# A change to a kernel

A Trainium2 kernel in Tile. Each change is traced through the code before it is run; then its result is given, and at the end why.

## The inputs

From the reference program:

~~~python
D_MODEL = 1024
BATCH = 1
SEQ = 1024
DEPTH = 2
CTX_LEN = 256
GRID_W = 64
EPS = 1e-6
MIN_FORGET = 1e-20
D_MIX = D_MODEL
HG_HEADS = 4
HG_DIM = 64
HG_WIDTH = HG_HEADS * HG_DIM
HG_CHUNK = 64
MLA_HEADS = 6
MLA_NOPE = 64
MLA_ROPE = 32
MLA_V = 64
MLA_Q_RANK = 256
MLA_KV_RANK = 128
MLA_WIDTH = MLA_HEADS * MLA_V
NA_HEADS = 6
NA_DIM = 64
NA_WIDTH = NA_HEADS * NA_DIM
NA_WIN_R = 8
NA_WIN_C = 16
HG_IN = 5 * HG_WIDTH
MLA_IN = MLA_Q_RANK + MLA_KV_RANK + MLA_ROPE
NA_IN = 3 * NA_WIDTH
D_IN = HG_IN + MLA_IN + NA_IN
ROPE_BASE = 10000.0
Q_BLOCK = 128
N_EXPERTS = 16
EC_CAPACITY = 2
F_EXPERT = 1024
kernel_name = 'hybrid_hgrn2_mla_natten_ec_dit'
_drawn_inputs = setup_inputs
def setup_inputs(seed: int = 0) -> dict:
    key = jax.random.key(seed)
    ks = jax.random.split(key, 22)
    def nrm(k, shape, scale):
        return jax.random.normal(k, shape, jnp.float32) * scale
    return {
        'x': nrm(ks[0], (BATCH, SEQ, D_MODEL), 1.0),
        'c': nrm(ks[1], (BATCH, D_MODEL), 1.0),
        'ctx': nrm(ks[2], (BATCH, CTX_LEN, D_MODEL), 1.0),
        'c_ctx': nrm(ks[3], (D_MODEL,), 1.0),
        'ada_w': nrm(ks[4], (DEPTH, D_MODEL, 6 * D_MODEL), 0.5 * D_MODEL ** -0.5),
        'ada_b': nrm(ks[5], (DEPTH, 6 * D_MODEL), 0.02),
        'norm_mix_g': 1.0 + nrm(ks[6], (DEPTH, D_MODEL), 0.02),
        'norm_ffn_g': 1.0 + nrm(ks[7], (DEPTH, D_MODEL), 0.02),
        'w_in': nrm(ks[8], (DEPTH, D_MODEL, D_IN), D_MODEL ** -0.5),
        'hgrn_lb_logits': nrm(ks[9], (2, DEPTH, HG_WIDTH), 0.1),
        'hgrn_onorm_g': 1.0 + nrm(ks[10], (DEPTH, HG_DIM), 0.02),
        'mla_qnorm_g': 1.0 + nrm(ks[11], (DEPTH, MLA_Q_RANK), 0.02),
        'mla_w_uq': nrm(ks[12], (DEPTH, MLA_Q_RANK, MLA_HEADS * (MLA_NOPE + MLA_ROPE)), MLA_Q_RANK ** -0.5),
        'mla_kvnorm_g': 1.0 + nrm(ks[13], (DEPTH, MLA_KV_RANK), 0.02),
        'mla_w_ukv': nrm(ks[14], (DEPTH, MLA_KV_RANK, MLA_HEADS * (MLA_NOPE + MLA_V)), MLA_KV_RANK ** -0.5),
        'na_rpb': nrm(ks[15], (DEPTH, NA_HEADS, 2 * NA_WIN_R - 1, 2 * NA_WIN_C - 1), 0.1),
        'w_out': nrm(ks[16], (DEPTH, D_MIX, D_MODEL), D_MIX ** -0.5),
        'router_w': nrm(ks[17], (DEPTH, D_MODEL, N_EXPERTS), D_MODEL ** -0.5),
        'exp_w1': nrm(ks[18], (DEPTH, N_EXPERTS, D_MODEL, F_EXPERT), D_MODEL ** -0.5),
        'exp_w3': nrm(ks[19], (DEPTH, N_EXPERTS, D_MODEL, F_EXPERT), D_MODEL ** -0.5),
        'exp_w2': nrm(ks[20], (DEPTH, N_EXPERTS, F_EXPERT, D_MODEL), F_EXPERT ** -0.5),
        'final_norm_g': 1.0 + nrm(ks[21], (D_MODEL,), 0.02),
    }
def setup_inputs(seed=0):
    import zlib
    import numpy as np
    out = dict(_drawn_inputs(seed))
    spreads = {}
    factors = {'ada_b': 2.783,
     'norm_mix_g': 7.059,
     'norm_ffn_g': 5.713,
     'hgrn_lb_logits': 6.769,
     'hgrn_onorm_g': 8.0,
     'mla_qnorm_g': 8.0,
     'mla_kvnorm_g': 8.0,
     'na_rpb': 8.0,
     'final_norm_g': 2.746}
    for name, (base, spread) in spreads.items():
        noise = np.random.default_rng([zlib.crc32(name.encode()), seed]).standard_normal(out[name].shape)
        drawn = base * np.exp(spread * noise) if base else spread * noise
        out[name] = __import__('jax').numpy.asarray(drawn.astype(out[name].dtype))
    for name, factor in factors.items():
        out[name] = (out[name] * factor).astype(out[name].dtype)
    return out
~~~

## The kernel

This version passes the check below. Parts that the changes do not touch are left out, as marked.

~~~python
import numpy as np
from contextlib import ExitStack
import concourse.bass as bass
import concourse.tile as tile
from concourse import mybir
F32 = mybir.dt.float32
F32R = mybir.dt.float32r
BF16 = mybir.dt.bfloat16
I32 = mybir.dt.int32
U32 = mybir.dt.uint32
AF = mybir.ActivationFunctionType
OP = mybir.AluOpType
# ... lines 13 to 18 left out
NT = 10
# ... lines 20 to 23 left out
TOKB = [(0, 512), (512, 512), (1024, 256)]
# ... lines 25 to 113 left out
class Net:
    def __init__(self, tc, I, out, dbg=None):
        self.tc, self.nc, self.I, self.out, self.dbg = tc, tc.nc, I, out, dbg or {}
# ... lines 117 to 120 left out
    def pool(self, name, bufs=1, space=None, side=None):
# ... lines 122 to 196 left out
        nc, I, cn = self.nc, self.I, self.cn
# ... lines 198 to 213 left out
    def ada_steps(self, l, b, wp, nk):
        nc, I = self.nc, self.I
# ... lines 216 to 219 left out
        def load(i):
            wt = []
            for g in range(4):
                t = wp.tile([128, nk, 512], F32, name="adaw", tag=f"w{g}")
                c0 = (4 * b + g) * 512
                nc.sync.dma_start(t, w[i * nk * 128:(i + 1) * nk * 128, c0:c0 + 512].rearrange("(k p) c -> p k c", p=128))
                wt.append(t)
            st["w", i] = wt
        def begin():
# ... lines 229 to 231 left out
            load(0)
        def product(i):
            if i + 1 < 8 // nk:
                load(i + 1)
# ... lines 236 to 271 left out
        return [begin] + [lambda i=i: product(i) for i in range(8 // nk)] + [end]
    def gate_rows(self, pool, n, r, name, g=None):
        nc = self.nc
        sel = pool.tile([128, 128], F32, name="sel", tag="sel", bufs=2)
        if g is None:
            g = pool.tile([128, 1024], F32, name=name)
        for h in range(2):
            b, p = divmod(2 * n + h, 4)
            sel = pool.tile([128, 128], F32, name="sel", tag="sel", bufs=2)
            row = 32 * p + r
            nc.vector.tensor_copy(sel, self.ident[:, row:row + 1].to_broadcast([128, 128]))
            ps = self.wide()
            self.mm(ps, sel, self.mod[self.l, b], True, True)
            nc.scalar.copy(g[:, h * 512:(h + 1) * 512], ps)
        return g
    def norm_rows(self, wk, xt):
        nc = self.nc
        junk = wk.tile([128, 1024], F32, name="junk", tag="tmp", bufs=1)
        ss = self.sm.tile([128, 1], F32, name="ss")
        nc.scalar.activation(junk, xt, AF.Square, accum_out=ss)
        sd = self.sm.tile([128, 1], F32, name="sd")
        nc.scalar.activation(sd, ss, AF.Sqrt, scale=1.0 / D, bias=self.eps)
        rs = self.sm.tile([128, 1], F32, name="rs")
        nc.vector.reciprocal(rs, sd)
        xn = wk.tile([128, 1024], F32, name="xn", tag="xn", bufs=1)
        nc.vector.tensor_scalar(xn, xt, rs, None, op0=OP.mult)
        return xn, rs
    def norm_T(self, wk, hH, hL):
        nc, l = self.nc, self.l
        def load(b):
            xts = []
            for i in range(TOKB[b][1] // 128):
                xt = wk.tile([128, 1024], F32, name="xt", tag="xt", bufs=4)
                nc.sync.dma_start(xt, self.x_src(l, 4 * b + i))
                xts.append(xt)
            return xts
        def rows(xts):
            nt = len(xts)
            ss = self.sm.tile([128, 4], F32, name="ss4")
            rs = self.sm.tile([128, 4], F32, name="rs4")
            xns = []
            for i, xt in enumerate(xts):
                junk = wk.tile([128, 1024], F32, name="junk", tag=f"junk{i % 2}")
                if i % SQV == 1:
                    nc.vector.scalar_tensor_tensor(junk, xt, 1.0, xt, op0=OP.mult, op1=OP.mult, accum_out=ss[:, i:i + 1])
                else:
                    nc.scalar.activation(junk, xt, AF.Square, accum_out=ss[:, i:i + 1])
                if i % 2 == 1:
                    z = slice(i - 1, i + 1)
                    nc.scalar.activation(rs[:, z], ss[:, z], AF.Sqrt, scale=1.0 / D, bias=self.eps)
                    nc.vector.reciprocal(rs[:, z], rs[:, z])
                    for j in (i - 1, i):
                        xn = wk.tile([128, 1024], F32, name="xn", tag="xn", bufs=4)
                        nc.vector.tensor_scalar(xn, xts[j], rs[:, j:j + 1], None, op0=OP.mult)
                        xns.append(xn)
            return xns
        def turn(pt, xns, i, dc):
            nc.tensor.transpose(pt[:, i * 128:(i + 1) * 128], xns[i][:, dc * 128:(dc + 1) * 128], self.ident)
        def put(b, pt, dc):
            n = TOKB[b][1]
            r = 0 if b < 2 else 1
            a, s = self.A[:, 0, r, dc:dc + 1], self.SH[:, 0, r, dc:dc + 1]
            h = wk.tile([128, 512], F32, name="h32", tag="h32", bufs=3)
            nc.scalar.activation(h[:, :n], pt[:, :n], AF.Identity, scale=a, bias=s)
            nc.vector.tensor_copy(hH[b][:, dc], h[:, :n])
            (nc.gpsimd if dc % 4 == 3 else nc.vector).tensor_tensor(
                hL[b][:, dc], h[:, :n], hH[b][:, dc].bitcast(F32), op=OP.subtract)
        def first(xns):
            pts = [self.one() for _ in range(3)] + [self.wide() for _ in range(3)]
            for i in range(4):
                for dc in range(6):
                    turn(pts[dc], xns, i, dc)
            yield
            for dc in range(8):
                if dc >= 6:
                    pt = self.one()
                    for i in range(4):
                        turn(pt, xns, i, dc)
                else:
                    pt = pts[dc]
                put(0, pt, dc)
            yield
        def others(blocks):
            for b, xts in blocks:
                xns = rows(xts)
                yield
                for dc in range(8):
                    pt = self.one()
                    for i in range(len(xns)):
                        turn(pt, xns, i, dc)
                    put(b, pt, dc)
                    yield
        return load, rows, first, others
    def project(self, es):
        nc, l, I = self.nc, self.l, self.I
        hp = es.enter_context(self.pool("hT", side="right"))
        wc, nq = self.wc, self.nq
        nqt = nq * 128
        hH = [hp.tile([128, 8, n], F32R, name=f"hH{b}") for b, (t0, n) in enumerate(TOKB)]
        hL = [hp.tile([128, 8, n], F32R, name=f"hL{b}") for b, (t0, n) in enumerate(TOKB)]
        wr = es.enter_context(self.pool("wraw", bufs=2, side="right"))
        nrm = ExitStack()
        nk = nrm.enter_context(self.pool("norm"))
        load, rows, first, others = self.norm_T(nk, hH, hL)
        nc.scalar.activation(self.sm.tile([128, 1], F32, name="sq0"), self.eps, AF.Sqrt)
        xns = rows(load(0))
        f0 = first(xns)
        next(f0)
        if l == 0:
            with self.pool("ada", bufs=2, side="right") as ap:
                for f in self.ada_steps(0, 0, ap, 2):
                    f()
        wp = es.enter_context(self.pool("wsplit", bufs=5, side="right"))
        st = es.enter_context(self.pool("stage", bufs=3, side="right"))
        w = I["w_in"][l]
        def piece(k0, kn, c0, cn_):
            raw = wr.tile([128, 1024], F32, name="raw", tag="raw")
            H = wp.tile([128, 1024], F32R, name="wH", tag="wH")
            Lo = wp.tile([128, 1024], F32R, name="wL", tag="wL")
            n = kn * cn_
            v = [z[:, :n].rearrange("p (k c) -> p k c", k=kn) for z in (raw, H, Lo)]
            nc.sync.dma_start(v[0], w[k0 * 128:(k0 + kn) * 128, c0:c0 + cn_].rearrange("(k p) c -> p k c", p=128))
            self.split(H[:, :n], Lo[:, :n], raw[:, :n], nc.gpsimd)
            return v[1], v[2]
        def chan(c0, blocks, emit, w=None):
            H, Lo = w or piece(0, 8, c0, 128)
            for b in blocks:
                t0, n = TOKB[b]
                ps = self.wide()
                m = 0
                for k in range(8):
                    for a, h in ((H, hH), (H, hL), (Lo, hH)):
                        self.mm(ps[:, :n], a[:, k], h[b][:, k], m == 0, m == 23)
                        m += 1
                emit(ps[:, :n], slice(t0, t0 + n))
        def tokens(c0, cn_, todo):
            per = 1024 // cn_ if cn_ <= 512 else 1
            per = {256: 4, 416: 2, 384: 2}[cn_]
            ws = [piece(k, per, c0, cn_) for k in range(0, 8, per)]
            for t, lo, emit in todo:
                ps = self.wide()
                b, o = t // 4, (t % 4) * 128
                m = 0
                for k in range(8):
                    H, Lo = ws[k // per]
                    for a, h in ((H, hH), (H, hL), (Lo, hH)):
                        self.mm(ps[:, :cn_ - lo], h[b][:, k, o:o + 128], a[:, k % per, lo:], m == 0, m == 23)
                        m += 1
                emit(t, ps[:, :cn_ - lo])
        allb = (0, 1, 2)
        qb = allb if wc else (0, 1)
        self.naq = self.dr.tile([3, 128, nqt], F32, name=f"naq{l}")
        self.nak = self.dr.tile([3, 128, 1280], F32, name=f"nak{l}")
        self.nav = self.dr.tile([NT, 128, 384], F32, name=f"nav{l}")
        def na_emit(dst, c, sc):
            def emit(ps, ts):
                n = ps.shape[1]
                s = st.tile([128, 512], F32, name="sC", tag="s")
                nc.scalar.mul(s[:, :n], ps, sc)
                nc.scalar.dma_start(dst[c, :, ts], s[:, :n])
            return emit
        na_cols = [(base + 128 * c, bl, na_emit(dst, c, sc)) for c in range(3)
                   for dst, base, bl, sc in ((self.nak, 2080, allb, 1.0), (self.naq, 1696, qb, 0.125))]
        lead = 4
        ws = [piece(0, 8, c0, 128) for c0, _, _ in na_cols[:2]]
        next(f0)
        more = [(1, load(1)), (2, load(2))]
        ahead = others(more)
        for b in allb:
            for i, (c0, bl, emit) in enumerate(na_cols[:lead]):
                if b == 0 and i + 2 < lead:
                    ws.append(piece(0, 8, na_cols[i + 2][0], 128))
                if b in bl:
                    chan(c0, (b,), emit, ws[i])
                for _ in range(5 if b == 0 else 0):
                    next(ahead, None)
        nrm.close()
        P = self.hg_es.enter_context(self.pool("hgrn_in"))
        self.q = P.tile([128, 2, nqt], F32, name="hq")
        self.f = [P.tile([128, 2, 1280], F32, name=f"hf{d}") for d in range(2)]
        self.gd = self.dr.tile([2, 128, nqt], F32, name=f"hgate{l}")
        self.vi = P.tile([128, NT, 256], F32, name="hv")
        if l > 0:
            lb = self.sm.tile([128, 2, 2, DEPTH], F32, name="lb", bufs=1)
            nc.sync.dma_start(lb, I["lbl"])
            mx = self.sm.tile([128, 2, 2], F32, name="lbm", bufs=1)
            nc.vector.tensor_reduce(mx, lb, op=OP.max, axis=AX.X)
            nc.vector.tensor_tensor(lb, lb, mx[:, :, :, None].to_broadcast([128, 2, 2, DEPTH]), op=OP.subtract)
            nc.scalar.activation(lb, lb, AF.Exp)
            nc.vector.tensor_reduce(mx, lb, op=OP.add, axis=AX.X)
            nc.vector.reciprocal(mx, mx)
            nc.vector.tensor_tensor(lb, lb, mx[:, :, :, None].to_broadcast([128, 2, 2, DEPTH]), op=OP.mult)
            self.lb = self.sm.tile([128, 2, 2], F32, name="lbv", bufs=1)
            self.lb1 = self.sm.tile([128, 2, 2], F32, name="lb1", bufs=1)
            nc.vector.tensor_copy(self.lb, lb[:, :, :, 1])
            for i in range(2, l + 1):
                nc.vector.tensor_tensor(self.lb, self.lb, lb[:, :, :, i], op=OP.add)
            nc.vector.tensor_scalar(self.lb1, self.lb, -1.0, 1.0, op0=OP.mult, op1=OP.add)
        for d in range(2):
            for c in range(2):
                def emit(ps, ts, d=d, c=c):
                    fv = self.f[d][:, c, ts]
                    nc.scalar.activation(fv, ps, AF.Sigmoid)
                    if l > 0:
                        nc.vector.tensor_scalar(fv, fv, self.lb1[:, d, c:c + 1], self.lb[:, d, c:c + 1],
                                                op0=OP.mult, op1=OP.add)
                    nc.vector.tensor_scalar(fv, fv, 1e-20, None, op0=OP.max)
                chan(512 + 256 * d + 128 * c, allb, emit)
        for c in range(2):
            chan(128 * c, qb, lambda ps, ts: nc.scalar.mul(self.q[:, c, ts], ps, 0.125))
        tokens(256, 256, [(t, 0, lambda t, ps: nc.vector.tensor_copy(self.vi[:, t], ps)) for t in range(NT)])
        for c in range(2):
            def emit(ps, ts):
                n = ps.shape[1]
                s = st.tile([128, 512], F32, name="sC", tag="s")
                nc.scalar.activation(s[:, :n], ps, AF.Sigmoid)
                nc.vector.tensor_tensor(s[:, :n], s[:, :n], ps, op=OP.mult)
                nc.scalar.dma_start(self.gd[c, :, ts], s[:, :n])
            chan(1024 + 128 * c, qb, emit)
        for c in na_cols[lead:]:
            chan(*c)
        def emit_v(t, ps):
            s = st.tile([128, 512], F32, name="sT", tag="s")
            nc.vector.tensor_copy(s[:, :384], ps)
            nc.scalar.dma_start(self.nav[t], s[:, :384])
        tokens(2464, 384, [(t, 0, emit_v) for t in range(NT)])
        self.cT = self.dr.tile([3, 128, 1280], F32, name=f"cT{l}")
        self.krd = self.dr.tile([32, 1280], F32, name=f"mkr{l}")
        lat = {}
        lp = es.enter_context(self.pool("lat", side="right"))
        cosT = lp.tile([128, 8, 32], F32, name="cosT")
        sinT = lp.tile([128, 8, 32], F32, name="sinT")
        nc.sync.dma_start(cosT, I["cos_tok"])
        nc.sync.dma_start(sinT, I["sin_tok"])
        lg = lp.tile([128, 3], F32, name="lg")
        nc.sync.dma_start(lg[:, 0:2], I["qg"][l])
        nc.sync.dma_start(lg[:, 2:3], I["kg"][l])
        def hv(a):
            return a.rearrange("p (h x k) -> p h x k", h=2, x=2)
        def emit_c(t, ps):
            b, i = divmod(t, 4)
            if i == 0:
                lat[b] = lp.tile([128, 4, 416], F32, name="latn", tag="latn")
            z = lat[b][:, i]
            o = 416 - ps.shape[1]
            junk = lp.tile([128, 256], F32, name="ljunk", tag="ljunk")
            ss = self.sm.tile([128, 2], F32, name="lss")
            for j, (c0, c1, m) in enumerate(((0, 256, 256), (256, 384, 128))):
                if c0 < o:
                    continue
                v = ps[:, c0 - o:c1 - o]
# ... lines 523 to 554 left out
    def hgrn(self):
        nc, l, I = self.nc, self.l, self.I
        with ExitStack() as es:
# ... lines 558 to 574 left out
            def qt_turns():
                while True:
                    yield from qts
            self.qts = qt_turns()
            order = ([8, 9] + list(range(8)), [9, 8] + list(range(7, -1, -1)))
            before = {(d, cur): (o[n - 1] if n else None) for d, o in enumerate(order) for n, cur in enumerate(o)}
# ... lines 581 to 595 left out
            next(live[0])
            next(live[1])
# ... lines 598 to 600 left out
            while live:
                for g in list(live):
# ... lines 603 to 605 left out
                    if next(g, None) is None:
# ... lines 607 to 647 left out
    def hgrn_group(self, wk, t0, nt, masks, St, Aall, Ttot):
# ... lines 649 to 689 left out
        if withq:
            kt = tl("kt", 512, 2)[:, :, :n]
            nc.vector.tensor_tensor(kt, K[0], K[1], op=OP.add)
            qt = next(self.qts)
# ... lines 694 to 701 left out
        for lev in range(HGRN_LEVELS):
# ... lines 703 to 709 left out
            if withq:
                qt = next(self.qts)
# ... lines 712 to 736 left out
            yield True
# ... lines 738 to 749 left out
        yield True
# ... lines 751 to 760 left out
        yield True
# ... lines 762 to 795 left out
    def turns(self, wk, P, keys, pt):
# ... lines 797 to 799 left out
        for gi, i0 in enumerate(range(0, len(keys), 4)):
            def go(gi=gi, i0=i0):
# ... lines 802 to 804 left out
                for i, (_, n) in enumerate(ks):
# ... lines 806 to 842 left out
    def na(self):
        nc, l, I = self.nc, self.l, self.I
        nq = self.nq
        with ExitStack() as es:
# ... lines 847 to 851 left out
            es.enter_context(self.tc.manual_schedule())
            V = one.tile([128, NT, 384], F32, name="naV")
            prep = {}
            def prepare(c, rnd=nc.gpsimd.tensor_copy):
                sp = prep[c] = {}
                def load():
                    for nm, src, n in (("q", self.naq, nq * 128), ("k", self.nak, 1280)):
                        for hh in range(2):
                            raw = rk.tile([128, 1280], F32, name=f"raw{nm}", tag=f"raw{nm}{hh}")
                            for half in range(2):
                                nc.sync.dma_start(raw[64 * half:64 * half + 64, :n], src[c, 64 * hh:64 * hh + 64])
                            sp["raw" + nm, hh] = raw
                    sp["bias"] = []
                    for hh in range(2):
                        b = bk.tile([128, 29 * 64], F32, name="bias", tag=f"bias{hh}")
                        nc.sync.dma_start(b, I["na_bias"][l, 2 * c + hh])
                        sp["bias"].append(b)
# ... lines 869 to 879 left out
                ops = [load]
# ... lines 881 to 887 left out
            def unit(c, t, hh, pr):
# ... lines 889 to 905 left out
                def scores():
# ... lines 907 to 920 left out
                    return [lambda i=i, x=x: span(i, *x) for i, x in enumerate(spans)]
# ... lines 922 to 957 left out
            for c in range(3):
                slot = [None] * per
                if c < 2:
                    for i, f in enumerate(pre[c]):
# ... lines 962 to 965 left out
            for i, f in enumerate(first[len(first) - late:] + [fetch]):
# ... lines 967 to 970 left out
        nc, l, I = self.nc, self.l, self.I
# ... lines 972 to 982 left out
    def mla(self, pre):
        nc, l, I = self.nc, self.l, self.I
# ... lines 985 to 989 left out
        with ExitStack() as es:
# ... lines 991 to 1001 left out
            def prepare(h):
                sp = {}
                def load():
                    Qf, Kf = (raws[h % 2 if len(raws) > 1 else 0].tile([96, 1280], F32, name=x, tag=x) for x in ("Qf", "Kf"))
                    nc.sync.dma_start(Kf[0:64], kd[h])
                    nc.sync.dma_start(Kf[64:96], krd)
                    nc.sync.dma_start(Qf[0:64, :nqt], qd[0][h])
                    nc.sync.dma_start(Qf[64:96, :nqt], qd[1][h])
                    sp["Q"], sp["K"] = Qf, Kf
# ... lines 1011 to 1014 left out
                ops = [load]
# ... lines 1016 to 1025 left out
            def bound(b, hh, i):
# ... lines 1027 to 1033 left out
                for j, (k0, n) in enumerate(cut):
# ... lines 1035 to 1045 left out
            def scores(b, j):
# ... lines 1047 to 1049 left out
                for hh in range(2):
# ... lines 1051 to 1053 left out
                    for m, (k, q) in enumerate(((KH, QH), (KH, QL), (KL, QH))):
# ... lines 1055 to 1093 left out
            blocks = [Block(c, *q) for c in range(3) for q in cuts[c][:1] + ((TOKB[2],) if nq == NT else ()) + cuts[c][1:]]
            steps = []
            for b in blocks:
# ... lines 1097 to 1099 left out
            for b in blocks:
# ... lines 1101 to 1105 left out
            room = [0 if len(b.keys) == 2 else b.n / 512 for b in blocks for _ in b.keys]
            for b in blocks[:0:-1]:
# ... lines 1108 to 1117 left out
            for c in range(2):
                s0 = next(b.start for b in blocks if b.c == c)
# ... lines 1120 to 1122 left out
                for i, f in enumerate([f for two in zip(ops[0][1:], ops[1][1:]) for f in two]):
                    steps[s0 + 2 + i * 3 // 4].append(f)
            b = blocks[0]
            early = es.enter_context(self.pool("mlaset0", side="right"))
            first = [prepare(h) for h in range(2)]
            with ExitStack() as e2:
                gen = self.mla_project(e2, qd, kd, V)
                operands(early, next(gen))
                next(gen)
                first[0][0]()
                next(gen)
                for f in first[0][1:] + first[1][:1]:
                    f()
                next(gen)
# ... lines 1137 to 1139 left out
                for t, _ in enumerate(gen):
# ... lines 1141 to 1149 left out
            es.enter_context(self.tc.manual_schedule())
# ... lines 1151 to 1156 left out
    def mla_project(self, es, qd, kd, V):
        nc, l, I = self.nc, self.l, self.I
# ... lines 1159 to 1194 left out
        blocks = [(0, 512), (512, 512), (1024, 256)]
        qblocks = blocks if nq == NT else blocks[:2]
# ... lines 1197 to 1208 left out
        def rope(i, c0, m):
# ... lines 1210 to 1229 left out
            up(ws["uq"], c0 + m, m, cH, blocks[:2], 2, emit_b)
        def nope(c, q, k):
# ... lines 1232 to 1241 left out
            if k:
                up(ws["ukv"], 128 * c, 128, vH, blocks, 1, emit_k)
            if q:
                up(ws["uq"], 128 * c, 128, cH, qblocks, 2, emit_q)
        yield stage()
# ... lines 1247 to 1249 left out
        yield
        nope(1, False, True)
        rope(1, 640, 64)
        yield
        nope(1, True, False)
        nope(2, True, True)
        yield
        for t in range(NT):
            ps = self.one()
            ts = slice(t * 128, t * 128 + 128)
            for m, (a, b) in enumerate(((0, 0), (0, 1), (1, 0))):
                self.mm(ps[:, :384], vH[b][:, ts], ws["ukv"][a][:, 0, 384:768], m == 0, m == 2)
            nc.scalar.copy(V[:, t], ps[:, :384])
            yield
    def w_out(self, es):
        nc, l, I = self.nc, self.l, self.I
# ... lines 1266 to 1284 left out
        with ExitStack() as e2:
# ... lines 1286 to 1319 left out
            for t in order:
# ... lines 1321 to 1327 left out
                xt = wk.tile([128, 1024], F32, name="xt", tag="xt")
# ... lines 1329 to 1344 left out
                for hf, ps in enumerate(pss):
# ... lines 1346 to 1369 left out
                if self.wc and t < 8:
                    for _ in range(4):
                        next(ctx, None)
# ... lines 1373 to 1395 left out
    def route(self, t0, nt, k):
# ... lines 1397 to 1414 left out
        for s in range(14, -1, -1):
# ... lines 1416 to 1428 left out
            yield s
# ... lines 1430 to 1446 left out
        yield
# ... lines 1448 to 1484 left out
    def moe(self):
        nc, l, I = self.nc, self.l, self.I
# ... lines 1487 to 1489 left out
        with ExitStack() as es:
# ... lines 1491 to 1494 left out
            def load(nm, e):
                first = e == 0 and nm == "w1"
                out = []
                for i in range(4):
                    raw = raws.tile([128, 2, 1024], F32, name="ew", tag="ew")
                    nc.sync.dma_start(raw, I[nm][l, e, i * 256:(i + 1) * 256].rearrange("(k p) f -> p k f", p=128))
                    for k in range(2):
                        H = high.tile([128, 1024], F32R, name="ewH", tag="ewH")
                        Lo = high.tile([128, 1024], F32R, name="ewL", tag="ewL")
                        nc.scalar.copy(H, raw[:, k])
                        turn[0] += 1
                        (nc.gpsimd if first or turn[0] % 6 == 0 else nc.vector).tensor_tensor(
                            Lo, raw[:, k], H.bitcast(F32), op=OP.subtract)
                        out.append((H, Lo, raw[:, k]))
                return out
# ... lines 1510 to 1542 left out
            def product(W, xs):
                ps = [self.wide() for _ in xs + xs[:1]]
                H, Lo = xs[0]
                for k0 in range(0, 8, CTXK):
                    for k in range(k0, k0 + CTXK):
                        WH, WL, _ = W[k]
                        for hf in range(2):
                            cs = slice(hf * 512, hf * 512 + 512)
                            for m, (a, w) in enumerate(((H, WH), (Lo, WH), (H, WL))):
# ... lines 1552 to 1577 left out
            def second(e, st, act):
                aT = act_turned(act)
                ps = product(load("w2", e), aT)
# ... lines 1581 to 1592 left out
            for e in range(NE):
                nxt = fetch(e + 1) if e + 1 < NE else None
                p1 = product(load("w1", e), xT)
# ... lines 1596 to 1601 left out
                p3 = product(load("w3", e), xT)
# ... lines 1603 to 1609 left out
    def final(self):
        nc = self.nc
        with self.pool("fin", bufs=8) as wk, self.pool("fin1", bufs=2) as one:
            fg = one.tile([128, 1024], F32, name="fg", tag="fg", bufs=1)
            nc.sync.dma_start(fg, bass.AP(tensor=self.I["fg"].tensor, offset=self.I["fg"].offset, ap=[[0, 128], [1, D]]))
            xts = []
            for t in range(8):
                xt = wk.tile([128, 1024], F32, name="xt", tag="xt")
                (nc.scalar if t % 2 else nc.sync).dma_start(xt, self.xd[DEPTH - 1][0][t * 128:(t + 1) * 128])
                xts.append(xt)
            for t, xt in enumerate(xts):
# ... lines 1621 to 1627 left out
def program(tc, I, out, dbg=None, stop=None):
# ... lines 1629 to 1636 left out
    I = {n: nc.dram_tensor(f"in_{n}", a.shape, mybir.dt.from_np(a.dtype), kind="ExternalInput").ap()
         for n, a in arrays.items()}
# ... lines 1639 to 1643 left out
~~~

## The check

Each version is built for the chip and then run in the instruction-level simulator with its race detector on. The run must end, and the outputs must be finite and agree with the reference within bounds. A version can fail by a data race, a semaphore race, a deadlock, NaN or inf, wrong values, a read of memory that it has not written, or a refusal by the build. The simulator fills memory that was never written with NaN and refuses most reads of bytes that still belong to an earlier tile. Tile gives a tile its slot at its first write; tiles of one tag take their slots in the order in which the code first writes them, while other ready work may be reordered; a deadlock over slots is found when the kernel is built.

## Change 1, to the kernel above

~~~diff
--- before.py
+++ after.py
@@ -352,8 +352,12 @@
                 put(0, pt, dc)
             yield
         def others(blocks):
-            for b, xts in blocks:
+            xts = load(blocks[0])
+            yield
+            for i, b in enumerate(blocks):
                 xns = rows(xts)
+                if i + 1 < len(blocks):
+                    xts = load(blocks[i + 1])
                 yield
                 for dc in range(8):
                     pt = self.one()
@@ -435,8 +439,8 @@
         lead = 4
         ws = [piece(0, 8, c0, 128) for c0, _, _ in na_cols[:2]]
         next(f0)
-        more = [(1, load(1)), (2, load(2))]
-        ahead = others(more)
+        ahead = others((1, 2))
+        next(ahead)
         for b in allb:
             for i, (c0, bl, emit) in enumerate(na_cols[:lead]):
                 if b == 0 and i + 2 < lead:
~~~

### Trace

1. The diff, hunk by hunk.
 - Hunk 1, `others(blocks)`: it now takes block numbers. It calls `load(blocks[0])` and yields once, then in each trip calls `rows(xts)` and, if a block remains, `xts = load(blocks[i + 1])`. It touches tag `xt` (4 slots of [128, 1024] F32), the sync queue and the generator's yield count. The index `i` is new in the outer loop.
 - Hunk 2, `project`: `more` goes, `ahead = others((1, 2))` comes, and one `next(ahead)` primes it. This touches where the loads of blocks 1 and 2 stand in the trace.

2. Names. `others` calls `load`, which is defined in `norm_T` as `def load(b)` and takes a block number. `blocks[0]` is 1, so `load(1)` runs with `TOKB[1][1] // 128` = 4 tiles at `4 * b + g`-style indices 4 to 7, through `self.x_src(l, 4 * b + i)`. `load(2)` gives 256 // 128 = 2 tiles, indices 8 and 9. Both match the old arguments. `more` has no other reader in the printed part of `project`; lines 523 to 554 are left out.

3. Does the reused `i` spoil the lookahead? The outer `for i, b in enumerate(blocks)` sets i = 0, `rows(xts)` has its own scope, then `if i + 1 < len(blocks)` reads i = 0 and loads `blocks[1]` = 2. Only afterwards does `for i in range(len(xns))` overwrite i, ending at 3. The next trip sets i = 1 from enumerate; 2 < 2 is false, so there is no third load and no index error. The inner `put(b, pt, dc)` uses b, which is untouched. Closed.

4. Does rebinding `xts` before the turns lose data? The turns read `xns`, which `rows` returned; every `xn` of a block is written inside `rows`, at `for j in (i - 1, i)`. With 4 tiles, i = 1 and i = 3 produce pairs 0,1 and 2,3; with 2 tiles, i = 1 produces both. Nothing after `rows` reads the old `xts`. Closed.

5. Yield count. Old generator: 1 + 8 for block 1, 1 + 8 for block 2, in all 18. New: 1 extra at the start, taken by `next(ahead)`, then the same 18. The consumer runs `for _ in range(5 if b == 0 else 0)` over `na_cols[:lead]`, lead = 4, so 20 steps in b = 0.
 - i = 0: rows(1), load(2), then dc 0 to 3.
 - i = 1: dc 4 to 7, then rows(2).
 - i = 2: block 2, dc 0 to 4; i = 3: dc 5 to 7, then the end, absorbed by the default None.
 So `hH[1]`, `hL[1]`, `hH[2]` and `hL[2]` are complete before b = 1 begins `chan(c0, (b,), ...)`. Without the priming step the total would be 19, still within 20. No product reads an unwritten block.

6. Slots of `xt`. `load(0)` takes four, and `rows(load(0))` is traced in full before the primed `load(1)`. Tiles of `load(1)` take the four slots as those readers finish. `load(2)` takes two slots, whose last readers are the Square pass and the `tensor_scalar` in rows(1). These are now traced before the load's first write, where formerly the write stood ahead of them. Could the sync queue block? `load(2)` waits for rows(1), which needs `load(1)`, earlier on that queue, and `xn` slots. The four block-0 `xn` tiles are freed by turns: dc 0 to 5 in the first `next(f0)`, dc 6 and 7 in the second, and that second `next(f0)` precedes `next(ahead)`. No wait points to later work.

7. Do the weight pieces get caught? At i = 0 a third `piece` is traced before the steps of `ahead`, and the fourth at i = 1. Their `raw` slots (2) are released by `self.split`, which takes only weight tiles. Four `wH` and `wL` are live against 5 slots. A later piece behind `load(2)` on the sync queue waits for rows(1), which uses no later piece. No cycle.

8. Overwriting `xt` by a DMA while an engine reads: the Trainium skill's DMA page requires a completion wait for dependent DMAs, and Tile's tracking supplies the waits between readers, release and the next tile's write. No new access bypasses tile handles. `nrm.close()` follows the exhausted generator, so no norm tile is touched afterwards. Operands, engines, PSUM calls and pool sizes are unchanged.

9. Weighing: the riskiest new access is the DMA of `load(2)` into slots just read by rows(1). It is closed by its place after `xns = rows(xts)` and the slot release that depends on those readers. The values are the same and the order of tags is the same. The forecast is a pass.

Verdict before the run: it passes the check (chance of passing: 96 in 100).

### Result

The version passed the check.

## Why change 1 passed

A near version deadlocked:

~~~text
DeadlockException: Deadlock detected!
Tile xt_324 (needed by I-325, InstDMACopy from kernel.py::305) is waiting for a slot of tag 'xt' (without tag= or offset=, a tile's tag is its name) of pool 'norm' (bufs=4); all of that tag's slots are held by xt_316, xt_318, xt_320, xt_322.
If the tiles on a line above must be live at the same time, raise bufs= for their tag or give some of them another tag.
  line 1641, in kernel: with tile.TileContext(nc) as tc:
~~~

From that version to this one:

~~~diff
--- before.py
+++ after.py
@@ -353,6 +353,10 @@
             yield
         def others(blocks):
-            for b, xts in blocks:
+            xts = load(blocks[0])
+            yield
+            for i, b in enumerate(blocks):
                 xns = rows(xts)
+                if i + 1 < len(blocks):
+                    xts = load(blocks[i + 1])
                 yield
                 for dc in range(8):
@@ -373,5 +377,4 @@
         nrm = ExitStack()
         nk = nrm.enter_context(self.pool("norm"))
-        nrm.enter_context(self.tc.manual_schedule())
         load, rows, first, others = self.norm_T(nk, hH, hL)
         nc.scalar.activation(self.sm.tile([128, 1], F32, name="sq0"), self.eps, AF.Sqrt)
@@ -437,6 +440,6 @@
         ws = [piece(0, 8, c0, 128) for c0, _, _ in na_cols[:2]]
         next(f0)
-        more = [(1, load(1)), (2, load(2))]
-        ahead = others(more)
+        ahead = others((1, 2))
+        next(ahead)
         for b in allb:
             for i, (c0, bl, emit) in enumerate(na_cols[:lead]):
~~~

The change could most easily break over tag `xt`, which has `bufs=4`. Block 1 needs four tiles and block 2 needs two more, and an old slot is free only after `rows` has read its tile. Here `xts = load(blocks[i + 1])` stands after `xns = rows(xts)`, so the readers of block 1 precede the first write of block 2's tiles.

The near version had `more = [(1, load(1)), (2, load(2))]`, with `rows` for block 1 still inside the unstarted generator, and also `nrm.enter_context(self.tc.manual_schedule())`. Its message says `xt_324` waits while `xt_316`, `xt_318`, `xt_320` and `xt_322` hold all four slots. These are likely block 1's tiles, with `xt_324` the first of block 2.

The kernel before the change had the same early loads but no manual schedule in `project`. The setup's rule that other ready work may be reordered let `rows` run and free the slots. The passing version has both protections. The new order under a manual schedule is not run. The deciding rule is that all slots of the tag are held while a manual schedule removes the reordering that would free them.

Data stay right because `xns` holds the normalised rows before `xts` is rebound, and the twenty steps in `b == 0` exhaust the generator's remaining eighteen yields.

The trace in hindsight. The forecast was right. Step 6 gave one of the two protections: four slots, and `load(2)` traced after the readers in `rows` of block 1. Step 5's count recomputes: eighteen yields after priming, nineteen without it, twenty steps taken.

Step 2 is false in "`4 * b + g`-style indices": `load` uses `4 * b + i`, giving 4 to 7 and then 8 and 9; `4 * b + g` belongs to `ada_steps`. The tile numbers it drew are right.

Step 2 left open other readers of `more` in left-out lines; the pass settles that no such read breaks the build. Step 8 rested on Tile's tracking of the slot reuse; the run with its race detector found nothing there, which does not settle the chip.

To carry over. When loads are hoisted or moved in a slotted tag, count the live tiles against `bufs` at each load. If a load needs slots whose readers come later in the code, check whether a manual schedule removes the reordering that would free them.
